# A change to a kernel

A Trainium2 kernel in raw Bass. Each change is traced through the code before it is run; then its result is given, and at the end why.

## The inputs

From the reference program:

~~~python
D_MODEL = 1024
BATCH = 1
SEQ = 128
DEPTH = 2
DEC_BATCH = 1
DEC_SEQ = 256
PAST_LEN = 128
GRID_W = 64
N_HEADS = 4
DK = D_MODEL // 8
DV = D_MODEL // 4
DK_TOT = N_HEADS * DK
DV_TOT = N_HEADS * DV
GATE_RANK = 16
GATE_TAU = 16.0
CHUNK = 64
N_GLA = (DEPTH + 1) // 2
N_MLSTM = DEPTH // 2
GLA_IN = 2 * DK_TOT + 2 * DV_TOT + 2 * GATE_RANK
MLSTM_IN = 2 * DK_TOT + 2 * DV_TOT + 4 * N_HEADS
N_GROUPS = 4
EXPERTS_PER_GROUP = 8
N_EXPERTS = N_GROUPS * EXPERTS_PER_GROUP
D_EXPERT = D_MODEL // 4
TOP_K_IN_GROUP = 2
DN_ALPHA = (2.0 * DEPTH) ** 0.25
DN_BETA = (8.0 * DEPTH) ** -0.25
LN_EPS = 1e-5
kernel_name = "hybrid_gla_mlstm_hmoe_diffusion_step"
F32 = jnp.float32
~~~

The reference program's inputs, by name, type and shape:

~~~text
x_prompt: float32 [1, 128, 1024]
x_sample: float32 [1, 256, 1024]
state_gla_S: float32 [1, 1, 2, 4, 128, 256]
state_mlstm_C: float32 [1, 1, 2, 4, 128, 256]
state_mlstm_n: float32 [1, 1, 2, 4, 128]
state_mlstm_m: float32 [1, 1, 2, 4]
c: float32 [1, 1024]
c_ctx: float32 [1024]
gla_w_in: float32 [1, 1024, 3104]
gla_w_gate: float32 [1, 2, 16, 512]
gla_b_gate: float32 [1, 2, 512]
gla_norm_g: float32 [1, 1024]
gla_w_out: float32 [1, 1024, 1024]
mlstm_w_in: float32 [1, 1024, 3088]
mlstm_b_gates: float32 [1, 4, 4]
mlstm_norm_g: float32 [1, 1024]
mlstm_w_out: float32 [1, 1024, 1024]
adaln_w: float32 [2, 1024, 6144]
adaln_b: float32 [2, 6144]
ln_g: float32 [2, 2, 1024]
ln_b: float32 [2, 2, 1024]
moe_w_group: float32 [2, 1024, 4]
moe_b_group: float32 [2, 4]
moe_w_expert: float32 [2, 1024, 32]
moe_b_expert: float32 [2, 32]
moe_w_gate: float32 [2, 32, 1024, 256]
moe_w_up: float32 [2, 32, 1024, 256]
moe_w_down: float32 [2, 32, 256, 1024]
~~~

## The kernel

This version passes the check below. Parts that the changes do not touch are left out, as marked.

~~~python
from contextlib import ExitStack
import numpy as np
import concourse.bass as bass
from concourse import mybir
F32 = mybir.dt.float32
BF16 = mybir.dt.bfloat16
I32 = mybir.dt.int32
ALU = mybir.AluOpType
ACT = mybir.ActivationFunctionType
AX = mybir.AxisListType.X
P = 128
D = 1024
# ... lines 13 to 113 left out
def backbone_step(nc, A, O):
    ctx = ExitStack()
    with ctx:
# ... lines 117 to 184 left out
        region = sb("region", [P, REGION])
# ... lines 186 to 314 left out
        S = {n: sem(n) for n in (
            "small_in", "c_in", "state_in", "consts", "sc_zero", "front_in", "mod_sb", "mod_cols", "mod_ready", "h_ready", "gate_ps", "gate_ev",
            "bias_in", "gate_st", "tokens_in", "rows_in", "z_acc", "ln_var", "ln_std", "ln_coef", "hat_a", "hat_d", "turn_a", "turn_d",
# ... lines 318 to 322 left out
            "h_out", "tok_ps", "tok_sb", "rt_ready", "list_col", "list_row", "gexp_in", "gexp", "assign", "ranks", "slots", "second", "lists", "diag_ready", "xg_first", "xg_ready",
# ... lines 324 to 478 left out
        def _(pool):
# ... lines 480 to 493 left out
            def bring_rows(x):
                pool.wait_ge(S["gate_st"], 32 * (x + 1))
                pool.dma_start(gate_row[:, :, :], gate_store[x:x + 1].broadcast_to([P, 2, D])).then_inc(S["rows_in"], 16)
                pool.dma_start(ln_row[:, :, :], A["lnrows"][x:x + 1].broadcast_to([P, 2, D])).then_inc(S["rows_in"], 16)
            def affine(x):
                pool.wait_ge(S["rows_in"], 32 * (x + 1))
# ... lines 500 to 1250 left out
        def _(act):
# ... lines 1252 to 1401 left out
            for l in range(DEPTH):
# ... lines 1403 to 1436 left out
                    f(mir[0:H], mir[0:H], ACT.Ln, bias=onet[0:H, 0:1]).then_inc(S["gate_sp"], 1)
                    for n in range(PJ_HEAD - 1):
                        project(l, 0, n)
                    act.wait_ge(S["gate_d"], 2 + 2)
                    for r in (einr[0:H], ulr[0:H], decr[:, :, :]):
                        ins = f(r, r, ACT.Exp)
                    ins = f(mir[0:H], mir[0:H], ACT.Exp, scale=-1.0)
                    ins.then_inc(S["rows_ready"], 1)
                    act.wait_ge(S["rows_ready"], 1)
                    for y, r in enumerate((wrow, einr)):
                        act.dma_start(row_store[:, :, y, :], r[0:H]).then_inc(S["rows_out"], 16)
                    project(l, 0, PJ_HEAD - 1)
                    act.wait_ge(S["colps"], 1)
                    f(cols[:, :, :], bank[7][:, 0:18 * H], ACT.Copy)
                    f(dec_ml, bank[7][:, 96:96 + 2 * H * NT], ACT.Copy).then_inc(S["colsb"], 1)
                    act.wait_ge(S["colsb"], 1)
                    act.wait_ge(S["rows_out"], 32)
                    act.wait_ge(S["x_new"], 2 * NT)
                    bring_rows(0)
                    bring_rows(1)
                    row_weights(0)
                    project(1, 1, 0)
                for h in range(H):
                    (attend_gla if l == 0 else attend_mlstm)(h)
                for m in range(MV):
                    k = MV * (H - 1) + m
                    act.wait_ge(S["ot_ready"], l * MV + m + 1)
                    f(oT[:, k, :], bank[TURN_BANK[m]][:, 0:N], ACT.Copy, scale=hng[:, l, k:k + 1]).then_inc(S["ot_sb"], 1)
                for t in range(NT):
                    hat(2 * l, t)
                    keep_hat(2 * l, t)
                for t in range(NT):
                    for q in range(2):
                        free(f(htok[:, t, q * 512:(q + 1) * 512], pj()[:, :], ACT.Copy))
                    act.wait_ge(S["pj_free"], n_pj[0])
                    act.dma_start(h_store[l][t * P:(t + 1) * P, :], htok[:, t, :]).then_inc(S["h_out"], 16)
                act.wait_ge(S["gexp_in"], 3 * l + 1)
                f(gsc[:, :, :], gsc[:, :, :], ACT.Exp).then_inc(S["gexp"], 1)
                act.wait_ge(S["gexp_in"], 3 * l + 2)
                f(R["dd"][:, :], R["dd"][:, :], ACT.Exp).then_inc(S["gexp"], 1)
                act.wait_ge(S["gexp_in"], 3 * l + 3)
                for group in ROW_GROUPS[1:]:
                    c = slice(group[0] * P, (group[-1] + 1) * P)
                    for t in range(NT):
                        ins = f(sel_b[:, t, c], slot_f[:, c], ACT.Abs, scale=-1.0, bias=slots[:, 1, t:t + 1])
                    own(ins)
                    f(sel_b[:, :, c], sel_b[:, :, c], ACT.Relu, scale=-1.0, bias=onet[:, 0:1]).then_inc(S["second"], 1)
                act.wait_ge(S["slots"], l * len(ROW_GROUPS) + 1)
                for s in range(SC):
                    for q in range(2):
                        free(f(xg[:, 4 * q:4 * q + 4, s * P:(s + 1) * P], pj()[:, :].rearrange("p (a c) -> p a c", a=4), ACT.Copy))
                    if s == SC_FIRST - 1:
                        act.wait_ge(S["pj_free"], n_pj[0])
                        act.sem_inc(S["xg_first"], 1)
                for y in range(4):
                    free(f(qrow[:, y, :], pj()[:, 0:N], ACT.Copy))
                act.wait_ge(S["pj_free"], n_pj[0])
                act.sem_inc(S["xg_ready"], 1)
                e0 = l * NE
                p0 = l * NE // G
                def gate(i):
                    act.wait_ge(S["gu_ready"], i + (p0 + 1))
                    f(sg, bank[6][:, 0:DE], ACT.Silu).then_inc(S["sg_ready"], 1)
                def keep_hidden(i, place=hidT):
                    act.wait_ge(S["ht_ready"], i + (p0 + 1))
                    f(place.rearrange("p a b -> p (a b)"), bank[7][:, 0:FE * P], ACT.Copy).then_inc(S["ht_sb"], 1)
                def cut_rows(i):
                    first = isinstance(i, int) and i == 0
                    if not first:
                        act.wait_ge(S["comb_done"], i + p0)
                    for y in range(2):
                        c = slice(y * HALF, (y + 1) * HALF)
                        act.wait_ge(S[("ya_sb", "yb_sb")[y]], i + (p0 + 1))
                        f(hi[:, c], ysb[:, 1, c], ACT.Copy).then_inc(S["y_cut"], 1)
                    for y in range(2):
                        c = slice(y * HALF, (y + 1) * HALF)
                        act.wait_ge(S["y_rest"], i * 2 + (2 * l * (NPAIR - 1) + y + 1))
                        f(mid[:, c], ysb[:, 1, c], ACT.Copy).then_inc(S["y_cut"], 1)
                def mix_gates(i):
                    act.wait_ge(S["cw_step"], i * 6 + 6 * (p0 + 1))
                    f(mixed, gate_row[:, 1, :], ACT.Copy, scale=wlat).then_inc(S["gate_mix"], 1)
                gate(0)
                keep_hidden(0)
                mix_gates(0)
                cut_rows(0)
                gate(1)
                mix_gates(1)
                with act.Fori(2, NPAIR - 1) as i:
                    keep_hidden(i - 1)
                    gate(i)
                    cut_rows(i - 1)
                    mix_gates(i)
                keep_hidden(NPAIR - 2)
                gate(NPAIR - 1)
                keep_hidden(NPAIR - 1, hidT_last)
                cut_rows(NPAIR - 2)
                act.wait_ge(S["lists"], l + 1)
                n_ext = act.value_load(xlisti[0:1, 2 * MAXL:2 * MAXL + 1], min_val=0, max_val=MAXL)
                with act.If(n_ext > 0):
                    with act.Fori(0, n_ext) as i:
                        act.wait_ge(X[l]["gu"], i + 2)
                        f(sg[CAP:P], bank[6][0:CAP, 0:DE], ACT.Silu).then_inc(X[l]["sg"], 1)
                        act.wait_ge(X[l]["ht"], i + 1)
                        f(hidT[:, :, CAP:P], bank[7][:, 0:FE * P].rearrange("p (a b) -> p a b", a=FE)[:, :, CAP:P], ACT.Copy).then_inc(X[l]["hts"], 1)
                if l == 0:
                    a, b, c = order(1)
                    hat(1, a)
                    hat(1, b)
                    keep_hat(1, a)
                    hat(1, c)
                    keep_hat(1, b)
                    keep_hat(1, c)
                else:
                    a, b, c = order(3)
                    hat(3, a)
                    hat(3, b)
                    last_rows(a)
                    hat(3, c)
                    last_rows(b)
                    last_rows(c)
        @block.vector
        def _(dve):
            steps = [0]
            def own(ins):
                steps[0] += 1
                ins.then_inc(S["dve_step"], 1)
                dve.wait_ge(S["dve_step"], steps[0])
            def behind(ins):
                steps[0] += 1
                return ins.then_inc(S["dve_step"], 1)
            def catch_up():
                dve.wait_ge(S["dve_step"], steps[0])
            def mod_rows(l, r):
                if (l, r) == (1, MROUNDS - 1):
                    dve.wait_ge(S["tok_ps"], len(ROW_GROUPS))
                else:
                    g, j = AT["mod", l, r * KD + KD - 1]
                    dve.wait_ge(used[j], g + 1)
                dve.wait_ge(S["bias_in"], 16 * (l * MROUNDS + r))
                if (l, r) != (0, 1):
                    dve.wait_ge(S["gate_st"], 32 * (0, 0, 1, 2, 2, 3)[l * MROUNDS + r])
                dve.tensor_tensor(modrow, bank[MOD_BANK[l, r]][:, :], biasrow, ALU.add).then_inc(S["mod_sb"], 1)
            def mod_columns(l, r):
                dve.wait_ge(S["mod_cols"], FRONT + l * MROUNDS + r + 1)
                c = slice(r * 2 * KD, (r + 1) * 2 * KD)
                got = bank[MOD_BANK[l, r]][:, :].rearrange("p (b c x) -> p c b x", b=MODN // P, c=CT)[:, :, :, 0:2]
                own(dve.tensor_copy(mod[:, l, c, :].rearrange("p (c b) s -> p c b s", c=CT), got))
                if r != 1:
                    a = (1 if r == 0 else 4) * KD
                    own(dve.tensor_scalar(mod[:, l, a:a + KD, :], mod[:, l, a:a + KD, :], 1.0, None, ALU.add))
                dve.sem_inc(S["mod_ready"], 1)
            def front_bias():
                for a in range(2):
                    b = bfront[:, a, :].unsqueeze(2).broadcast_to([P, KD, 2])
                    behind(dve.tensor_scalar(mod[:, 0, a * KD:(a + 1) * KD, :], b, float(a), None, ALU.add))
            def modulate(k):
                dve.wait_ge(S["mod_cols"], k + 1)
                got = bank[COLUMN_BANK][:, 4 * k:4 * k + 4].rearrange("p (a s) -> p a s", a=2)
                own(dve.tensor_tensor(mod_front[:, k], got, mod_front[:, k], ALU.add))
                for s, a, z in STREAMS:
                    ins = dve.tensor_scalar(hT[:, k, a:z], xT[:, k, a:z], mod[:, 0, KD + k, s:s + 1],
                                            mod[:, 0, k, s:s + 1], ALU.mult, ALU.add)
                ins.then_inc(S["h_ready"], 1)
            def fold(x):
                l, p = AFTER[x]
                scale, shift = (mod[:, l, i * KD:(i + 1) * KD, :] for i in (p + 1, p))
# ... lines 1603 to 1737 left out
            for l in range(DEPTH):
# ... lines 1739 to 1879 left out
                dve.wait_ge(S["rows_in"], 32 * (x + 1))
# ... lines 1881 to 1983 left out
                def bring_x(i):
                    off = [dve.value_load(offi[0:1, bass.ds(i * G + u, 1)], min_val=0, max_val=NS) for u in range(G)]
                    if isinstance(i, int) and i < 2:
                        dve.wait_ge(S[("xg_first", "xg_ready")[i]], l + 1)
# ... lines 1988 to 1994 left out
                    mod_columns(1, 2)
                ob = lambda a: a[0:MAXL, :].unsqueeze(1).broadcast_to([MAXL, MAXJ, NE])
                more, pos, start, key, pick = xrow
                own(dve.tensor_tensor(more, ob(cnt), jcap[:, :, :], ALU.is_gt))
                flat = lambda a: a.rearrange("p a b -> p (a b)")
                own(dve.memset(xone, 1.0))
                own(dve.tensor_tensor_scan(flat(pos), xone, flat(more), 0.0, ALU.mult, ALU.add))
                own(dve.tensor_tensor(key, pos, more, ALU.mult))
                own(dve.tensor_copy(xcount[:, :], flat(pos)[0:1, MAXJ * NE - 1:MAXJ * NE]))
                own(dve.tensor_tensor(start, ob(offs), jcap[:, :, :], ALU.add))
                own(dve.tensor_scalar(start, start, float(-NS), None, ALU.add))
                for y, what in enumerate((eidx[:, :, :], start, jcap[:, :, :])):
                    own(dve.scalar_tensor_tensor(out=pick, in0=key, scalar=rank_f[:, 0:1], in1=what, op0=ALU.is_equal, op1=ALU.mult))
                    own(dve.tensor_reduce(xcol[:, y:y + 1], flat(pick), AX, ALU.add))
                for y in range(3):
                    own(dve.tensor_scalar(xdiag[:, y, :], ident[0:MAXL, 0:MAXL], xcol[:, y:y + 1], None, ALU.mult))
                dve.sem_inc(S["list_col"], 1)
                def keep_hidden(i):
                    dve.wait_ge(S["sg_ready"], i + (p0 + 1))
                    dve.tensor_tensor(hid, sg, bank[6][:, DE:2 * DE], ALU.mult).then_inc(S["hid_ready"], 1)
                def gated(b, y):
                    c = slice(y * HALF, (y + 1) * HALF)
                    return dve.tensor_tensor(ysb[:, 1, c], b, mixed[:, c], ALU.mult)
                def keep_y(i):
                    first = isinstance(i, int) and i == 0
                    dve.wait_ge(S["gate_mix"], 2 * i + (2 * l * (NPAIR - 1) + 1))
                    dve.scalar_tensor_tensor(out=mixed, in0=gate_row[:, 0, :], scalar=wctx, in1=mixed, op0=ALU.mult, op1=ALU.add)\
                        .then_inc(S["gate_mix"], 1)
                    dve.wait_ge(S["gate_mix"], 2 * i + (2 * l * (NPAIR - 1) + 2))
                    dve.wait_ge(S["ya_ready"], i + (p0 + 1))
                    if not first:
                        dve.wait_ge(S["comb_done"], i + p0)
                    gated(bank[6][:, :], 0).then_inc(S["ya_sb"], 1)
                    dve.wait_ge(S["yb_ready"], i + (p0 + 1))
                    gated(bank[7][:, :], 1).then_inc(S["yb_sb"], 1)
                def cut_y(i):
                    c0 = l * (NPAIR - 1)
                    dve.tensor_scalar(onehot, cwp, 0.0, None, ALU.is_gt)
                    for y in range(2):
                        c = slice(y * HALF, (y + 1) * HALF)
                        dve.wait_ge(S["y_cut"], i * 4 + (4 * c0 + y + 1))
                        dve.tensor_tensor(ysb[:, 1, c], ysb[:, 1, c], hi[:, c], ALU.subtract).then_inc(S["y_rest"], 1)
                    last = isinstance(i, int) and i == NPAIR - 2
                    if not last:
                        pair_weights(i + 1)
                    for y in range(2):
                        c = slice(y * HALF, (y + 1) * HALF)
                        dve.wait_ge(S["y_cut"], i * 4 + (4 * c0 + y + 3))
                        ins = dve.tensor_tensor(lo[:, c], ysb[:, 1, c], mid[:, c], ALU.subtract)
                    ins.then_inc(S["cw_ready"], 1)
                    if last:
                        pair_weights(i + 1)
                def keep_last_y():
                    for y, (got, done) in enumerate((("ya_ready", "ya_sb"), ("yb_ready", "yb_sb"))):
                        c = slice(y * HALF, (y + 1) * HALF)
                        dve.wait_ge(S[got], p0 + NPAIR)
                        for s in (1, 0):
                            ins = dve.tensor_tensor(ylast[s][:, c], bank[6 + y][:, :], gate_row[:, s, c], ALU.mult)
                        ins.then_inc(S[done], 1)
                def weights(col, step, done):
                    dve.tensor_copy(pcol[:, :], col).then_inc(step, 1)
                    dve.wait_ge(step, done + 1)
                    dve.scalar_tensor_tensor(out=cwp, in0=qrow[:, 0, :], scalar=pcol[:, 0:1], in1=qrow[:, 2, :],
                                             op0=ALU.is_equal, op1=ALU.mult).then_inc(step, 1)
                    dve.scalar_tensor_tensor(out=ctmp, in0=qrow[:, 1, :], scalar=pcol[:, 0:1], in1=qrow[:, 3, :],
                                             op0=ALU.is_equal, op1=ALU.mult).then_inc(step, 1)
                    dve.wait_ge(step, done + 3)
                    return dve.tensor_tensor(cwp, cwp, ctmp, ALU.add)
                def pair_weights(i):
                    done = i * 6 + 6 * p0
                    weights(colq[:, bass.ds(i, 1)], S["cw_step"], done).then_inc(S["cw_step"], 1)
                    dve.wait_ge(S["cw_step"], done + 4)
                    dve.tensor_reduce(wlat, cwp[:, P:N], AX, ALU.add).then_inc(S["cw_step"], 1)
                    dve.tensor_reduce(wctx, cwp[:, 0:P], AX, ALU.add).then_inc(S["cw_step"], 1)
                dve.wait_ge(S["list_row"], l + 1)
                own(dve.tensor_copy(xlist[:, 0:MAXL], bank[7][:, 0:MAXL]))
                own(dve.tensor_scalar(xlist[:, MAXL:2 * MAXL], bank[7][:, MAXL:2 * MAXL], float(NS), None, ALU.add))
                behind(dve.tensor_copy(xlisti[:, 0:2 * MAXL], xlist[0:1, :]))
                behind(dve.tensor_copy(xlisti[:, 2 * MAXL:2 * MAXL + 1], xcount[:, :]))
                own(dve.tensor_scalar(colx[:, :], xlist[:, 0:MAXL], float(CAP), colw[:, 0:1], ALU.mult, ALU.add))
# ... lines 2075 to 2084 stand in the diff
                bring_x(2)
                with dve.Fori(2, NPAIR - 1) as i:
                    keep_hidden(i)
                    bring_x(i + 1)
                    keep_y(i - 1)
                    cut_y(i - 1)
                keep_hidden(NPAIR - 1)
                keep_y(NPAIR - 2)
                cut_y(NPAIR - 2)
                keep_last_y()
                for y in range(2):
                    r, c = slice(y * CAP, (y + 1) * CAP), slice(y * HALF, (y + 1) * HALF)
                    behind(dve.tensor_copy(gate_x[r], gate_row[r, :, c]))
                catch_up()
                n_ext = dve.value_load(xlisti[0:1, 2 * MAXL:2 * MAXL + 1], min_val=0, max_val=MAXL)
                with dve.If(n_ext > 0):
                    with dve.Fori(0, n_ext) as i:
                        off = dve.value_load(xlisti[0:1, bass.ds(i + MAXL, 1)], min_val=0, max_val=NS)
                        dve.wait_ge(X[l]["gu"], i + 1)
                        take(off, 0).then_inc(X[l]["xs"], 1)
                        dve.wait_ge(X[l]["sg"], i + 1)
                        dve.tensor_tensor(hid[CAP:P], sg[CAP:P], bank[6][CAP:P, 0:DE], ALU.mult).then_inc(X[l]["hid"], 1)
                        dve.wait_ge(X[l]["cb"], i * NT + NT)
                        weights(colx[:, bass.ds(i, 1)], X[l]["cw"], i * 4).then_inc(X[l]["cw"], 1)
                        dve.wait_ge(X[l]["yb"], i + 2)
                        for s, done in ((1, X[l]["yas"]), (0, X[l]["ybs"])):
                            dve.tensor_tensor(ysb[:, s, 0:HALF], bank[7][:, :], gate_x[:, s, :], ALU.mult).then_inc(done, 1)
                x = 2 * l + 1
                if l == 0:
                    fold(x)
                dve.wait_ge(S["rows_in"], 32 * (x + 1))
                dve.wait_ge(S["x_new"], NT * x)
                a, b, c = order(x)
                dve.wait_ge(X[l]["cb"], n_ext * NT + 1)
                joined(x, a, 0)
                joined(x, a, 1)
                dve.wait_ge(X[l]["cb"], n_ext * NT + 2)
                joined(x, b, 0)
                hat(x, a)
                joined(x, b, 1)
                dve.wait_ge(X[l]["cb"], n_ext * NT + NT)
                dve.sem_inc(S["acc_done"], 1)
                joined(x, c, 0)
                hat(x, b)
                joined(x, c, 1)
                if l == 0:
                    keep_hat(x, a)
                hat(x, c)
                if l == 0:
                    keep_hat(x, b)
                    keep_hat(x, c)
def kernel(x_prompt, x_sample, state_gla_S, state_mlstm_C, state_mlstm_n, state_mlstm_m, c, c_ctx,
           gla_w_in, gla_w_gate, gla_b_gate, gla_norm_g, gla_w_out,
           mlstm_w_in, mlstm_b_gates, mlstm_norm_g, mlstm_w_out,
           adaln_w, adaln_b, ln_g, ln_b,
           moe_w_group, moe_b_group, moe_w_expert, moe_b_expert, moe_w_gate, moe_w_up, moe_w_down):
    import concourse.bacc as bacc
    from concourse.bass_utils import run_bass_kernel_spmd
    def feat(a):
        a = np.asarray(a)
        a = a.reshape(a.shape[:-1] + (a.shape[-1] // P, P))
        return np.moveaxis(a, -1, 0)
    def rows(a, cols):
        a = np.asarray(a)[:, cols]
        return a.reshape(-1, P, a.shape[1]).transpose(1, 0, 2).reshape(P, -1)
    def tokens(a):
        return np.asarray(a).reshape(-1, KD, P).transpose(2, 1, 0)
    r_ = np.r_
    w_mod = np.asarray(adaln_w).reshape(DEPTH, KD, P, MROUNDS, PIECE).transpose(0, 3, 1, 2, 4).reshape(DEPTH * MROUNDS * KD, P, PIECE)
    front = np.asarray(adaln_w)[0, :, 0:PIECE].reshape(KD, P, 2, KD, P).transpose(3, 1, 0, 2, 4).reshape(KD, P, PIECE)
    w_mod = np.concatenate([front, w_mod[KD:]])
    w_in, w_out = [], []
    qk, vo = H * DK, 2 * H * DK
    ro = vo + H * DV
    for w in (gla_w_in, mlstm_w_in):
        for h in range(H):
            w_in.append(rows(w[0], r_[h * DK:(h + 1) * DK, qk + h * DK:qk + (h + 1) * DK]))
            both = rows(w[0], r_[vo + h * DV:vo + (h + 1) * DV, ro + h * DV:ro + (h + 1) * DV])
            w_in += [both[:, 0:PIECE], both[:, PIECE:]]
    go = ro + H * DV
# ... lines 2165 to 2221 left out
~~~

## The check

Each version is built for the chip and then run in the instruction-level simulator with its race detector on. The run must end, and the outputs must be finite and agree with the reference within bounds. A version can fail by a data race, a semaphore race, a deadlock, NaN or inf, wrong values, a read of memory that it has not written, or a refusal by the build. The simulator fills memory that was never written with NaN and refuses most reads of bytes that still belong to an earlier tile. The race detector takes semaphore waits and drains, with what follows from them, as order. Queue order serves between TensorE's matmuls and transposes, except in the row-tile case below; on another engine it does not order a compute instruction's write after an earlier compute instruction's read, whatever the distance. It also counts as data races, when nothing orders them, two engines on one PSUM bank and 32-partition quadrant, reads included; two matmuls from different row tiles of one tiling mode into one bank and quadrant; and two Pool instructions in which different Q7 cores both read or both write the same 16 partitions, the cores being counted from each operand's start partition. A wait on an engine's compute instruction covers its earlier compute instructions. Most reads of SBUF or PSUM bytes last written under another tensor's name are refused, padding included.

## Change 1, to the kernel above

~~~diff
--- before.py
+++ after.py
@@ -2075,10 +2075,11 @@
                 own(dve.scalar_tensor_tensor(out=colx[:, :], in0=bank[7][:, 2 * MAXL:3 * MAXL], scalar=float(FAR // CAP), in1=colx[:, :],
                                              op0=ALU.mult, op1=ALU.add))
                 dve.sem_inc(S["lists"], 1)
-                dve.wait_ge(S["rows_in"], 32 * (2 * l + 2))
+                dve.wait_ge(S["xg_ready"], l + 1)
+                pair_weights(0)
                 keep_hidden(0)
                 bring_x(1)
-                pair_weights(0)
+                dve.wait_ge(S["rows_in"], 32 * (2 * l + 2))
                 keep_y(0)
                 cut_y(0)
                 keep_hidden(1)
~~~

### Trace

1. The diff, in order. The DVE wait `S["rows_in"] >= 32 * (2 * l + 2)` leaves its place after `sem_inc(S["lists"], 1)`. A wait `S["xg_ready"] >= l + 1` takes that place. `pair_weights(0)` moves ahead of `keep_hidden(0)` and `bring_x(1)`; it touches `pcol`, `cwp`, `ctmp`, `wlat`, `wctx`, `qrow`, `colq` and `cw_step`. The `rows_in` wait returns just before `keep_y(0)`, which reads `gate_row`.

2. The new wait: can it hang? ACT increments `xg_ready` with `act.sem_inc(S["xg_ready"], 1)`, after the four `qrow` copies and before `gate(0)`. The old order had DVE wait in `keep_hidden(0)` for `sg_ready >= p0 + 1`, which ACT produces in `gate(0)`, later in ACT's own stream. So DVE could not pass that point without `xg_ready` having been raised. For l=0 the value is 1 and for l=1 it is 2, one increment per layer. The wait adds no cycle.

3. Does `pair_weights(0)` read `qrow` too early? ACT writes `qrow[:, y, :]` through `free(...)`, waits `pj_free >= n_pj[0]`, then raises `xg_ready`. DVE's first `qrow` read now follows `dve.wait_ge(S["xg_ready"], l + 1)`. `colq` has its writer in left-out lines; the move passes `keep_hidden(0)` and `bring_x(1)`, neither of which is shown writing it.

4. The counting of `cw_step`: `weights` gives 1 for the copy, 2 for the two scalar_tensor_tensor ops and 1 for the add; the reduces give 2, so 6 in all. For l=0, `done` is 0, its waits are 1, 3 and 4, and the end value is 6. For l=1 it starts from 6*p0, and the calls with i = 0..NPAIR-1 keep the count consistent. No other increment is inserted, so no semaphore race comes from this.

5. Overwriting in layer 1: are `wlat` or `wctx` still being read? `wlat` was last read by `mix_gates(NPAIR - 2)`, whose `gate_mix` increment DVE awaited in `keep_y(NPAIR - 2)` of layer 0, as it did its own `wctx` read. `cwp` was used by the combining work; DVE waited `X[0]["cb"] >= n_ext * NT + NT` before leaving layer 0. Nothing new stands open here.

6. `keep_hidden(0)` and `bring_x(1)` ahead of the `rows_in` wait: `keep_hidden` reads `sg` and bank 6 and writes `hid`, with no `gate_row`. The printed part of `bring_x` reads `offi` and waits on the xg semaphores. DVE's own first read of `gate_row[:, 0, :]` in this stretch, in `keep_y(0)`, follows the moved wait. On DVE alone the move closes.

7. Who else reads `gate_row`? ACT does, in `mix_gates(0)`: `act.wait_ge(S["cw_step"], i * 6 + 6 * (p0 + 1))` and then `f(mixed, gate_row[:, 1, :], ACT.Copy, scale=wlat)`. The writer is the Pool-issued DMA in `bring_rows(2l+1)`, `pool.dma_start(gate_row[:, :, :], ...)`, which raises `rows_in` by 16, with `ln_row` giving the other 16. For l=0 the rows are in at 32 * 2 = 64. `mix_gates` has no `rows_in` wait.

8. Before the change the chain was: DMA completes, DVE waits `rows_in >= 64`, then `pair_weights(0)` takes `cw_step` to 6, then ACT waits for 6 and reads. DVE's wait reached ACT through `cw_step`. Now `cw_step` reaches 6 with `rows_in` possibly still at 32. ACT may then read `gate_row[:, 1, :]` while the DMA is writing it. For l=1 the same holds with 128.

9. Does another printed edge bring `rows_in` to ACT? `gate(0)` waits `gu_ready`. `keep_hidden(0)` on ACT waits `ht_ready`, which hangs on DVE's `hid_ready`, now raised before the `rows_in` wait. The earlier ACT waits are `gexp_in`, `slots` and projection banks from the router and gather; DVE's printed list work has no `rows_in` wait either. Pool's `affine(1)` wait, in layer 0, belongs to the later stage. The instruction that waits for the rows, `keep_y(0)`, comes after, and itself needs `gate_mix` from ACT. The Trainium skill's page "DMA: Bandwidth & Descriptors" says that only the full completion count shows landed data, so issuing the DMA early orders nothing. Pool, PE and part of the DVE stream are left out, so a hidden edge cannot be excluded.

10. Later trips: `mix_gates(1)` waits for `cw_step` of `pair_weights(1)`, called in `cut_y(0)` after the moved `rows_in` wait. It is ordered, so only trip 0 of each layer is exposed.

11. Weighing: counts, hangs and the `qrow` read close. The fault met first is ACT's `mix_gates(0)` read of `gate_row[:, 1, :]`, unordered with the DMA write of that tensor. Values may well come out right if the DMA is early, but the race detector goes by order. The forecast is a data race.

Verdict before the run: it fails with a data race (chance of passing: 10 in 100).

### Result

The version failed with a data race.

~~~text
RaceCondition: Single-core race (core 0)
READ(region) without proper synchronization with prior op WRITE(region) that updates rows_in to 48, but this READ only waited on rows_in >= 32. The prior op is SDMA packets on SWDGE queue 0 (qPoolDynamic) engines 0,1,2,3,4,5,6,7,8,9,10,11,12,13,14,15 (#30 on engine 0).
Prior Instruction I-779 :  PL DMACopy wait:S[gate_st]>=64 out=[dt.float32@region_set+20396:[[24492, 128], [1, 2048]]] in=[dt.float32@gate_store_set+2048:[[0, 128], [1, 2048]]] queue=qPoolDynamic mode=Copy oob_is_err=True cce_op=AluOpType.bypass single_packet=False ant_dge_precooked=False  update:S[rows_in]+=16
Current Instruction I-3838 : ACT Activation wait:S[cw_step]>=6 out=[dt.float32@region_set+14976:[[24492, 128], [1, 1024]]] in=[dt.float32@region_set+21420:[[24492, 128], [1, 1024]], 0, dt.float32@region_set+13696:[[24492, 128], [1, 1]], 0] func=ActivationFunctionType.Copy  update:S[gate_mix]++1
~~~

## Trying a fix

Steps 7 and 8 found this fault. The Pool copy (`gate_st` >= 64, `rows_in` to 48) writes `gate_row` from offset 20396; ACT's read at 21420, 1024 further, is `gate_row[:, 1, :]` in `mix_gates(0)`, behind only `cw_step` >= 6. ACT needs its own full-count `rows_in` wait.

~~~diff
--- before.py
+++ after.py
@@ -1518,4 +1518,5 @@
                 gate(0)
                 keep_hidden(0)
+                act.wait_ge(S["rows_in"], 32 * (2 * l + 2))
                 mix_gates(0)
                 cut_rows(0)
~~~

ACT now waits for 64 in layer 0 and 128 in layer 1 before its first read; later trips follow in its stream. No count changes. Before the change ACT already stood behind these values through `cw_step`, so a new deadlock is unlikely. The remaining risk is some left-out consumer of `hid_ready` or of the `bring_x(1)` signal that also drew order from the old DVE wait; that weighs little. Chance of passing: 87 in 100.

The patched version passed the check.

The pass bears out that ACT lacked an order behind the row DMAs, though the patched version was not run on a chip. The wait cures the fault and keeps all of the reordering on DVE. It gives up only ACT starting `mix_gates(0)` before the rows are in, which was the fault. Putting DVE's `rows_in` wait back ahead of `pair_weights(0)` would also order the read, but would take back part of the change.

## Why change 1 failed

A semaphore carries to its waiter what the signalling engine had waited for before the increment, and nothing that it waits for later. This follows from the check's rule that waits, with what follows from them, are order. In the passing kernel DVE's `rows_in` wait stood ahead of every `cw_step` increment of `pair_weights(0)`, and so protected ACT's read too. On a chip ACT could mix stale or half-written gate values whenever the DMA is late, so the hazard is real.

The trace in hindsight. The forecast was right, and by the true cause. Steps 7 and 8 decided it, and both hold. Step 9 left open a hidden edge in the left-out lines; the failing run settles that for layer 0. It stopped there, so the l=1 case of step 8 was never reported as a race of its own; the patched version, whose added wait covers both layers, passes. Step 3 left the writer of `colq` to unseen lines; the patched version keeps the moved `pair_weights(0)` and raises no complaint there.

To carry over. When a wait is moved later past an instruction whose semaphore another engine awaits, check whether that engine relied on the wait through the semaphore for data of its own, here a DMA-filled row.
